# A change to a kernel

A Trainium2 kernel in raw Bass. Each change is traced through the code before it is run; then its result is given, and at the end why.

## The inputs

From the reference program:

~~~python
D_MODEL = 1024
BATCH = 1
SEQ = 512
DEPTH = 1
HEAD_DIM = 64
ROPE_THETA = 10000.0
NORM_EPS = 1e-6
NEG = -1e30
NSA_HEADS = 12
NSA_KV_GROUPS = 3
NSA_HPG = NSA_HEADS // NSA_KV_GROUPS
CMP_BLOCK = 32
CMP_STRIDE = 16
CMP_HIDDEN = 256
SLC_BLOCK = 64
SLC_TOPK = 16
WIN_SIZE = 512
SLC_Q_BLOCK = 64
WIN_Q_BLOCK = 128
DIL_PAIRS = ((128, 1), (512, 4), (2048, 16))
DIL_GROUPS = len(DIL_PAIRS)
DIL_HPG = 4
DIL_HEADS = DIL_GROUPS * DIL_HPG
DIL_NKEYS = max(w // d + 1 for w, d in DIL_PAIRS)
DIL_Q_BLOCK = 128
D_FF = 4 * D_MODEL
Q_A_COLS = NSA_HEADS * HEAD_DIM
KV_A_COLS = NSA_KV_GROUPS * HEAD_DIM
GATE_A_COLS = 3 * NSA_HEADS
QKV_B_COLS = DIL_HEADS * HEAD_DIM
IN_SIZES = (Q_A_COLS, KV_A_COLS, KV_A_COLS, KV_A_COLS, KV_A_COLS, KV_A_COLS, KV_A_COLS,
            GATE_A_COLS, QKV_B_COLS, QKV_B_COLS, QKV_B_COLS, D_MODEL, D_MODEL)
IN_COLS = sum(IN_SIZES)
SPLIT_POINTS = tuple(int(c) for c in np.cumsum(IN_SIZES)[:-1])
DEPTH_2 = 2
DIFF_HEADS = 4
SB_HEADS = 8
def setup_inputs(seed=0):
    out = dict(first_inputs(seed))
    for name, value in second_inputs(seed + 1).items():
        if name != "x":
            out[name + "_2"] = value
    return out
def setup_inputs(seed=0):
    import zlib
    import numpy as np
    out = dict(_drawn_inputs(seed))
    spreads = {}
    factors = {'norm1_g': 8.0,
     'q_norm_a': 8.0,
     'k_norm_cmp': 8.0,
     'k_norm_slc': 8.0,
     'k_norm_win': 8.0,
     'cmp_k_pos': 4.713,
     'q_norm_b': 8.0,
     'k_norm_b': 8.0,
     'norm2_g': 2.931,
     'norm_attn_2': 4.731,
     'b_gate_2': 8.0,
     'diff_lambda_2': 5.814,
     'diff_subln_2': 29.142,
     'norm_ffn_2': 4.293,
     'norm_final_2': 7.961}
    for name, (base, spread) in spreads.items():
        noise = np.random.default_rng([zlib.crc32(name.encode()), seed]).standard_normal(out[name].shape)
        drawn = base * np.exp(spread * noise) if base else spread * noise
        out[name] = __import__('jax').numpy.asarray(drawn.astype(out[name].dtype))
    for name, factor in factors.items():
        out[name] = (out[name] * factor).astype(out[name].dtype)
    return out
~~~

## The kernel

This version passes the check below. Parts that the changes do not touch are left out, as marked.

~~~python
from contextlib import ExitStack
import concourse.bass as bass
from concourse import mybir
F32 = mybir.dt.float32
F32R = mybir.dt.float32r
BF16 = mybir.dt.bfloat16
ALU = mybir.AluOpType
ACT = mybir.ActivationFunctionType
AX_X = mybir.AxisListType.X
P = 128
S = 512
D = 1024
QT = S // P
KT = D // P
HD = 64
HALF = HD // 2
EPS = 1e-6
BANK = 512
NEG = -1e30
CMP_HEADS = 4
LAG_TURN, LAG_OUT = 3, 5
FF2 = 2816
LAYERS = 2
NSA_HEADS, NSA_GROUPS = 12, 3
CMP_N, CMP_PAD, CMP_STRIDE, CMP_LEN = 31, 32, 16, 32
CMP_HID = 256
CMP_COLS = S + 2 * CMP_STRIDE
CMP_ROWS = 2 * (CMP_COLS // CMP_STRIDE) + CMP_PAD
DIL_GROUPS, DIL_HPG = 3, 4
BLK = 4
RAW_RING, SPLIT_RING = 2, 3
BLK_COLS = BLK * BANK
GELU_A, GELU_B = 0.044715, 1.5957691216057308
CAUSAL, BAND, MOD4, MOD4C, MOD16, MOD16C, STRICT = range(7)
N_MASK = 7
(G_QA, G_KC, G_KS, G_KW, G_QB, G_KB) = range(6)
C_COS, C_SIN, C_COSC, C_SINC, C_VALID, C_ID = 0, 256, 512, 576, 640, 641
C_SPREAD = C_ID + P
C_ALL = C_SPREAD + 96
M_ALL = N_MASK * P + QT * CMP_PAD
class Block:
    def __init__(self, pieces, split=True):
        self.pieces, self.split = pieces, split
        self.kts = max(p[5] + p[2] for p in pieces)
        self.width = max(p[6] + p[4] for p in pieces)
class Panel:
    def __init__(self, blocks, width, kts=None, rope=None, turn=False, twice=False, query=False, dest=None, tile0=0,
                 col=0, src=None, up=False, group=0, tiles=0, split_at=None):
        self.blocks, self.width, self.kts = blocks, width, kts
        self.rope, self.turn, self.twice, self.query = rope, turn, twice, query
        self.dest, self.tile0, self.col, self.src = dest, tile0, col, src
        self.up, self.group, self.tiles, self.split_at = up, group, tiles, split_at
def panel(pieces, kts=KT, row=0, **what):
    blocks, k = [], 0
    while k < kts:
        n = min(BLK, kts - k)
        at, ps = 0, []
        for m, c, w in pieces:
            ps.append((m, row + k * P, n, c, w, 0, at))
            at += w
        blocks.append(Block(ps))
        k += n
    return Panel(blocks, at, kts=kts, **what)
def make_plan():
# ... lines 65 to 67 left out
    first = [
        ("norm", [], dict(gain="norm1")),
        ("proj", [
# ... lines 71 to 75 left out
            panel([(w, kw, 192)], rope=G_KW, dest="kw", tile0=0, twice=True),
            panel([(w, kc + 192, 192)], turn=True, dest="cmp_in", tile0=3, twice=True)], dict(who="nsa")),
        ("compress", [Panel([Block([(m, k * 8 * P, 8, 0, CMP_HID, 0, 0)], split=False)
                             for m in ("cmp_k_w1", "cmp_v_w1") for k in range(2)], CMP_HID)], {}),
        ("attend", [], dict(who="nsa")),
        ("turn", [], dict(src="y_nsa", tiles=6, tile0=0)),
        ("proj", [
            *[panel([(w, qb + 256 * n, 256)], rope=G_QB, dest="qb", tile0=2 * n, query=True) for n in range(3)],
            *[panel([(w, kb + 256 * n, 256)], rope=G_KB, dest="kb", tile0=2 * n) for n in range(3)],
            panel([(w, vb, 512)], dest="vb", col=0),
            panel([(w, vb + 512, 256)], dest="vb", col=512)], dict(who="dil")),
        ("attend", [], dict(who="dil")),
        ("turn", [], dict(src="y_dil", tiles=2, tile0=6)),
        ("gates", [panel([(w, gm + 512 * n, 512)]) for n in range(4)], dict(bias=False)),
# ... lines 90 to 97 left out
    layer = [
        ("norm", [], dict(gain="norm_attn")),
        ("proj", [
            panel([(w, 0, 512)], rope=-1, dest="dq", tile0=0, query=True),
            panel([(w, 512, 512)], rope=-1, dest="dk", tile0=0),
            panel([(w, 1024, 512)], dest="dv", col=0)], dict(who="diff")),
        ("attend", [], dict(who="diff")),
        ("subln", [], {}),
        ("turn", [], dict(src="y_diff", tiles=4, tile0=0, gain="subln")),
        ("proj", [
            panel([(w, 1536, 512)], turn=True, dest="dq", tile0=0, query=True),
            panel([(w, 2048, 512)], turn=True, dest="dk", tile0=0),
            panel([(w, 2560, 512)], dest="dv", col=0)], dict(who="stick")),
        ("attend", [], dict(who="stick")),
        ("turn", [], dict(src="y_diff", tiles=4, tile0=4)),
        ("gates", [panel([(w, 3072 + 512 * n, 512)]) for n in range(4)], dict(bias=True)),
# ... lines 114 to 134 left out
def attention_units(who):
    units, sets = [], 0
    for i in range(QT):
        w = (i + 1) * P
        diag = [(i * P, CAUSAL)]
        if who == "nsa":
            for h0 in range(0, NSA_HEADS, CMP_HEADS):
                units.append(dict(i=i, h=h0, br=0, set=sets, slot=0, size=CMP_HEADS, vd=HD, head0=h0, cmp=True,
                                  width=P, j0=0, nj=1))
                sets += 1
            for h0 in range(0, NSA_HEADS, 4):
                for br in range(2):
                    for hh in range(4):
                        units.append(dict(i=i, h=h0 + hh, br=br, set=sets, slot=br * 4 + hh, size=8, vd=HD, head0=h0,
                                          width=w, j0=0, nj=i + 1, masks=diag))
                sets += 1
        if who == "dil":
            for h0 in range(0, DIL_HPG, 2):
                for g in range(DIL_GROUPS):
                    for hh in range(2):
                        j0 = max(0, i - 1) if g == 0 else 0
                        off, own = ((BAND, CAUSAL), (MOD4, MOD4C), (MOD16, MOD16C))[g]
                        units.append(dict(i=i, h=g * DIL_HPG + h0 + hh, br=g, set=sets, slot=g * 2 + hh, size=6, vd=HD,
                                          head0=h0, width=(i + 1 - j0) * P, j0=j0, nj=i + 1 - j0,
                                          masks=[((j - j0) * P, own if j == i else off) for j in range(j0, i + 1)]))
                sets += 1
        if who == "diff":
            for h0 in range(0, 4, 2):
                for hh in range(2):
                    for c in range(2):
                        units.append(dict(i=i, h=(h0 + hh) * 2 + c, br=c, set=sets, slot=hh * 2 + c, size=4, vd=P,
                                          head0=h0, width=w, j0=0, nj=i + 1, masks=diag))
                sets += 1
        if who == "stick":
            for h in range(8):
                units.append(dict(i=i, h=h, br=0, set=sets, slot=h, size=8, vd=HD, head0=0,
                                  width=w, j0=0, nj=i + 1, masks=[(i * P, STRICT)]))
            sets += 1
    sizes = [0] * sets
    for u in units:
        u.setdefault("cmp", False)
        sizes[u["set"]] = 0 if u["cmp"] else 1
    plain = [o for o in range(sets) if sizes[o]]
    for s, u in enumerate(units):
        n = plain.index(u["set"]) if not u["cmp"] else 0
        u["place"] = n % 4
        u["before"] = plain[n - 4] if n >= 4 else None
        u["ends_set"] = s == len(units) - 1 or units[s + 1]["set"] != u["set"]
    return units, sets
def build(nc, A, out):
# ... lines 185 to 207 left out
    def adds(stage):
# ... lines 209 to 224 left out
        if kind == "attend":
            units, sets = attention_units(how["who"])
            n = len(units)
            a.update(scores=n, probs=n, probs_turned=n, pT_act=n // 2, pT_dve=n // 2, outs=n, combined=sets)
            if how["who"] == "stick":
                a.update(stick_scan=n, stick_weights=n)
            else:
                a.update(negmax=n)
            if how["who"] == "nsa":
                a.update(cmp_den=3 * QT)
            if how["who"] == "dil":
                a.update(lse_gap=sets, lse_exp=sets)
            if how["who"] == "diff":
                a.update(lam_dots=1, lam_exps=1)
        if kind == "subln":
# ... lines 240 to 251 left out
        a.update(split_blocks=spl)
        return a
    def turn_tiles(p):
        return p.width // HD if p.twice else p.width // P
# ... lines 256 to 262 left out
    def value(st, name, n, loop):
        v = st[2]["base"].get(name, 0) + n
        return v if loop is None else v + loop * per_layer[name]
    with ExitStack() as ctx:
        def sb(name, shape, dt=F32, scope=ctx):
            return scope.enter_context(nc.sbuf_tensor(name, shape, dt))
        def sem(name):
            return ctx.enter_context(nc.semaphore(name))
# ... lines 271 to 280 left out
        small = sb("small", [P, 192])
# ... lines 282 to 291 left out
        def four(t):
            return [t[:, n, :] for n in range(4)]
# ... lines 294 to 353 left out
        ps = [ctx.enter_context(nc.psum_tensor(f"bank{b}", [P, BANK], F32)) for b in range(8)]
# ... lines 355 to 369 left out
        def staging(st):
            return dict(nsa=(stage_s, stage_t, stage_u), dil=stage_dil, diff=(stage_s, stage_t, stage_u),
                        stick=(None, None, stage_two))[st[2]["who"]]
        def of_blocks(n, scale, loop):
            return n * scale if loop is None else n * scale + loop * (per_layer_blocks * scale)
        def view(ring, slot, b):
            return ring[:, slot, 0:b.kts * b.width].rearrange("p (k n) -> p k n", k=b.kts)
        def raw_direct(b):
            return raw[:, b.raw % RAW_RING, :].rearrange("p (k n) -> p k n", k=8)
# ... lines 379 to 385 left out
        def landing(b, loop):
            return landed_at[b.raw] if loop is None else landed_at[b.raw] + loop * layer_landed[b.raw % RAW_RING]
        split_list = [b for b in blocks if b.split]
        class Splitter:
            def __init__(self, eng, which):
                self.eng, self.which, self.next = eng, which, 0
# ... lines 392 to 408 left out
        def last_block(p):
            return p.blocks[-1].spl
        def bank_count(p, q, loop):
            n = 4 * last_block(p) + q + 1
            return n if loop is None else n + loop * (4 * per_layer_blocks)
        def bank_set(k):
            return 4 * (k % 2)
        CONST_LOADS, MORE_LOADS, LAYER_LOADS = 2, 12, 5
        def gain_col(st):
            return gcol[:, dict(norm1=0, norm2=1, norm_attn=2, norm_ffn=3)[st[2]["gain"]], :]
        def turn_gain(st):
            return (lambda t: sub_col[:, 1:2]) if st[2].get("gain") == "subln" else None
        def bufs(who):
            return dict(nsa=nsa_bufs, dil=dil_bufs, diff=two_bufs, stick=two_bufs)[who]
        def evac(eng, st, loop, units, t, pT, copy, args, name):
            u = units[t]
            eng.wait_ge(sm["probs_turned"], value(st, "probs_turned", t + 1, loop))
            if t >= 4:
                eng.wait_ge(sm["outs"], value(st, "outs", t - 3, loop))
            n = slice(0, u["nj"] * P)
            copy(pT[t % 4][:, n], ps[4 + t % 2][:, n], *args).then_inc(sm[name], 1)
# ... lines 430 to 451 left out
        def _(act):
# ... lines 453 to 476 left out
            def turn(st, loop, hi, tiles, tile0, gain):
                for t in range(tiles):
                    act.wait_ge(sm["turned_ps"], value(st, "turned_ps", t + 1, loop))
                    nc.scalar.activation(hi[:, tile0 + t, :], ps[t % 8][:, :], ACT.Copy,
                                         scale=1.0 if gain is None else gain(t)).then_inc(sm["split_hi"], 1)
# ... lines 482 to 543 left out
                    act.wait_ge(sm["pre_ps"], value(st, "pre_ps", kv + 1, loop))
                    nc.scalar.activation(cmp_pre[0:CMP_ROWS, kv, :], ps[kv][0:CMP_ROWS, 0:CMP_HID],
                                         ACT.Copy).then_inc(sm["pre"], 1)
                    act.wait_ge(sm["gate_arg"], value(st, "gate_arg", kv + 1, loop))
                    nc.scalar.activation(hid_s[:, :], hid_s[:, :], ACT.Sigmoid).then_inc(sm["gate_sig"], 1)
                    if kv == 0:
                        act.wait_ge(sm["mean"], value(st, "mean", 1, loop))
                        nc.scalar.activation(small[0:96, 1:2], small[0:96, 1:2], ACT.Sqrt).then_inc(sm["root"], 1)
                act.wait_ge(sm["turned_ps"], value(st, "turned_ps", 1, loop))
                for n in range(2):
                    r = slice(n * HD, (n + 1) * HD)
                    ins = nc.scalar.activation(kc_T[r, :, n, :],
                                               ps[6][r, 0:96].rearrange("p (g c) -> p g c", g=3), ACT.Copy)
                ins.then_inc(sm["turned"], 1)
                act.wait_ge(sm["cmp_ps"], value(st, "cmp_ps", 2, loop))
                for n in range(CMP_HEADS):
                    r = slice(n * CMP_PAD, (n + 1) * CMP_PAD)
                    ins = nc.scalar.activation(vc[r, :, n, :], ps[5][r, 0:192].rearrange("p (g d) -> p g d", g=3),
                                               ACT.Copy)
                ins.then_inc(sm["cmp_v"], 1)
            def attend(st, loop):
                who = st[2]["who"]
                units, sets = attention_units(who)
                probs, pT, parts = bufs(who)
                if who == "diff":
                    act.wait_ge(col_in, loop * (16 * LAYER_LOADS) + 16 * LAYER_LOADS)
                    act.wait_ge(sm["lam_dots"], value(st, "lam_dots", 1, loop))
                    nc.scalar.activation(small[:, 2:4], small[:, 0:2], ACT.Exp).then_inc(sm["lam_exps"], 1)
                for s in range(len(units) + LAG_OUT):
                    if s < len(units):
                        u = units[s]
                        W, o = u["width"], u["set"]
                        src = ps[s % 4][:, 0:W]
                        if s >= 4:
                            act.wait_ge(sm["probs_turned"], value(st, "probs_turned", s - 3, loop))
                        if who == "stick":
                            if s >= 2:
                                act.wait_ge(sm["stick_scan"], value(st, "stick_scan", s - 1, loop))
                            act.wait_ge(sm["scores"], value(st, "scores", s + 1, loop))
                            nc.scalar.activation(probs[:, s % 4, 0:W], src, ACT.Sigmoid)
                            nc.scalar.activation(stick_rem[:, s % 2, 0:W], src, ACT.Sigmoid,
                                                 scale=-1.0).then_inc(sm["probs"], 1)
                        elif u["cmp"]:
                            act.wait_ge(sm["negmax"], value(st, "negmax", s + 1, loop))
                            nc.scalar.activation(probs[:, s % 4, 0:W], cmp_x[:, u["h"] // CMP_HEADS, :],
                                                 ACT.Exp).then_inc(sm["probs"], 1)
                        else:
                            if u["slot"] == 0 and u["before"] is not None:
                                act.wait_ge(sm["combined"], value(st, "combined", u["before"] + 1, loop))
                            act.wait_ge(sm["negmax"], value(st, "negmax", s + 1, loop))
                            nc.scalar.activation(probs[:, s % 4, 0:W], src, ACT.Exp,
                                                 bias=negmax_t[:, u["place"], u["slot"]:u["slot"] + 1],
                                                 accum_out=den_t[:, u["place"], u["slot"]:u["slot"] + 1]
                                                 ).then_inc(sm["probs"], 1)
                    t = s - LAG_TURN
                    if 0 <= t < len(units) and t % 2 == 0:
                        evac(act, st, loop, units, t, pT, nc.scalar.activation, (ACT.Copy,), "pT_act")
                    if who == "dil" and s >= 2 and s - 2 < len(units) and units[s - 2]["ends_set"]:
                        o = units[s - 2]["set"]
                        act.wait_ge(sm["lse_gap"], value(st, "lse_gap", o + 1, loop))
                        nc.scalar.activation(small[:, 0:6], small[:, 0:6], ACT.Exp).then_inc(sm["lse_exp"], 1)
            def subln(st, loop):
                act.wait_ge(sm["mean"], value(st, "mean", 1, loop))
                nc.scalar.activation(small[:, 16:32], small[:, 16:32], ACT.Sqrt).then_inc(sm["root"], 1)
            def gates(st, loop):
                for k, p in enumerate(st[1]):
                    spl.upto(st, last_block(p) + SPLIT_RING, loop)
                    for q in range(4):
                        act.wait_ge(products, bank_count(p, q, loop))
                        t = 4 * k + q
                        nc.scalar.activation(gate_T[:, t, :], ps[bank_set(k) + q][:, :], ACT.Sigmoid,
                                             bias=bgate[:, t:t + 1] if st[2]["bias"] else 0.0
                                             ).then_inc(sm["gated"], 1)
            def mix(st, loop):
                for k, p in enumerate(st[1]):
                    spl.upto(st, last_block(p) + SPLIT_RING, loop)
                    for q in range(2):
                        t = 2 * k + q
                        act.wait_ge(sm["mixed"], value(st, "mixed", t + 1, loop))
                        nc.scalar.activation(h_hi[:, t, :], part_a[:, t % 2, :],
                                             ACT.Copy).then_inc(sm["split_hi"], 1)
            def add(st, loop):
                for p in st[1]:
                    spl.upto(st, last_block(p) + SPLIT_RING, loop)
# ... lines 628 to 684 left out
        def _(pool):
# ... lines 686 to 710 left out
            def attend(st, loop):
                units, _ = attention_units("stick")
                probs = bufs("stick")[0]
                for s, u in enumerate(units):
                    W = u["width"]
                    pool.wait_ge(sm["stick_scan"], value(st, "stick_scan", s + 1, loop))
                    nc.gpsimd.tensor_tensor(probs[:, s % 4, 0:W - 1], probs[:, s % 4, 0:W - 1],
                                            stick_after[:, s % 2, 1:W], ALU.mult).then_inc(sm["stick_weights"], 1)
            def mix(st, loop):
                for t in range(8):
                    pool.wait_ge(sm["parts"], value(st, "parts", t + 1, loop))
                    nc.gpsimd.tensor_tensor(part_a[:, t % 2, :], part_a[:, t % 2, :], part_b[:, t % 2, :],
                                            ALU.add).then_inc(sm["mixed"], 1)
                    pool.wait_ge(sm["split_hi"], value(st, "split_hi", t + 1, loop))
                    nc.gpsimd.tensor_tensor(h_lo[:, t, :], part_a[:, t % 2, :], h_hi[:, t, :].bitcast(F32),
                                            ALU.subtract).then_inc(sm["split_lo"], 1)
            def ffn(st, loop):
                t = 0
                for p in st[1]:
                    if not p.up:
                        continue
                    for q in range(p.tiles):
                        pool.wait_ge(sm["split_hi"], value(st, "split_hi", t + 1, loop))
                        nc.gpsimd.tensor_tensor(m_lo[:, p.tile0 + q, :], hid_m[:, t % 2, :],
                                                m_hi[:, p.tile0 + q, :].bitcast(F32),
                                                ALU.subtract).then_inc(sm["split_lo"], 1)
                        t += 1
            def stage(st, loop):
                f = dict(proj=proj, attend=attend, mix=mix, ffn=ffn).get(st[0])
                if f and not (st[0] == "attend" and st[2]["who"] != "stick") and not (st[0] == "proj" and st[2]["who"] == "stick"):
                    f(st, loop)
                    pool.drain().then_inc(stage_end, 1)
                else:
                    pool.sem_inc(stage_end, 1)
                pool.wait_ge(sm["stage_end"], value(st, "stage_end", 4, loop))
# ... lines 746 to 775 left out
        def _(dve):
            spl = Splitter(dve, "lo")
            def turn(st, loop, hi, lo, tiles, tile0, gain):
                for t in range(tiles):
                    dve.wait_ge(sm["split_hi"], value(st, "split_hi", t + 1, loop))
                    nc.vector.scalar_tensor_tensor(lo[:, tile0 + t, :], ps[t % 8][:, :],
                                                   1.0 if gain is None else gain(t),
                                                   hi[:, tile0 + t, :].bitcast(F32), ALU.mult,
                                                   ALU.subtract).then_inc(sm["split_lo"], 1)
# ... lines 785 to 917 left out
            def combine(st, loop, who, u, half):
# ... lines 919 to 923 left out
                w = small[:, 16:24]
                if who == "dil" and half == 0:
                    dve.drain()
                    nc.vector.tensor_reduce(small[:, 8:10], nm[:, 0:6].rearrange("p (g h) -> p h g", g=3), AX_X,
# ... lines 928 to 934 left out
                dve.wait_ge(sm["outs"], value(st, "outs", u["at"] + 1, loop))
                if who == "stick":
                    nc.vector.tensor_copy(y_two[:, i, :], bank[:, :]).then_inc(sm["combined"], 1)
                    return
                if who == "nsa":
                    gate = g_nsa[:, i, :].rearrange("p (h b) -> p b h", b=3)
                    nc.vector.reciprocal(small[:, 8:8 + n], den[:, 0:n])
# ... lines 942 to 950 left out
                    nc.vector.tensor_tensor(w.rearrange("p (b h) -> p b h", b=2),
                                            small[:, 8:16].rearrange("p (b h) -> p b h", b=2),
                                            gate[:, 1:3, h0:h0 + 4], ALU.mult)
                if who == "dil":
                    dve.wait_ge(sm["lse_exp"], value(st, "lse_exp", o + 1, loop))
                    nc.vector.tensor_tensor(small[:, 24:30], small[:, 0:6], den[:, 0:6], ALU.mult)
# ... lines 957 to 962 left out
                    nc.vector.tensor_tensor(w[:, 0:6].rearrange("p (g h) -> p g h", g=3),
                                            small[:, 0:6].rearrange("p (g h) -> p g h", g=3),
                                            small[:, 32:34].unsqueeze(1).to_broadcast([P, 3, 2]), ALU.mult)
                if who == "diff":
                    nc.vector.reciprocal(w[:, 0:4], den[:, 0:4])
                    dve.drain()
# ... lines 969 to 972 left out
                nc.vector.tensor_tensor(parts[:, 0:cols].rearrange("p (n d) -> p n d", n=n),
                                        bank[:, 0:cols].rearrange("p (n d) -> p n d", n=n),
                                        w[:, 0:n].unsqueeze(2).to_broadcast([P, n, u["vd"]]),
                                        ALU.mult).then_inc(sm["combined"], 1)
                dve.drain()
                if who == "diff":
                    pr = parts[:, 0:512].rearrange("p (h c d) -> p h c d", h=2, c=2)
                    nc.vector.tensor_tensor(y_two[:, i, h0 * P:(h0 + 2) * P].rearrange("p (h d) -> p h d", h=2),
                                            pr[:, :, 0, :], pr[:, :, 1, :], ALU.add)
                    return
                if who == "nsa":
                    y = y_nsa[:, i, h0 * HD:(h0 + 4) * HD]
                    for br in range(2):
                        nc.vector.tensor_tensor(y, y, parts[:, 256 * br:256 * br + 256], ALU.add)
                        dve.drain()
                    return
                y = y_dil[:, i, h0 * HD:(h0 + 2) * HD]
                nc.vector.tensor_tensor(y, parts[:, 0:128], parts[:, 128:256], ALU.add)
                dve.drain()
                nc.vector.tensor_tensor(y, y, parts[:, 256:384], ALU.add)
            def attend(st, loop):
                who = st[2]["who"]
                units, sets = attention_units(who)
                pT = bufs(who)[1]
                for s, u in enumerate(units):
                    u["at"] = s
                if who == "diff":
                    dve.wait_ge(col_in, loop * (16 * LAYER_LOADS) + 16 * LAYER_LOADS)
                    lam = lam_in[:, :].rearrange("p (a b d) -> p a b d", a=2, b=2)
                    prod = bufs(who)[2][:, 0:2 * HD].rearrange("p (a d) -> p a d", a=2)
                    nc.vector.tensor_tensor(prod, lam[:, :, 0, :], lam[:, :, 1, :], ALU.mult)
                    dve.drain()
                    nc.vector.tensor_reduce(small[:, 0:2], prod, AX_X, ALU.add).then_inc(sm["lam_dots"], 1)
                    dve.wait_ge(sm["lam_exps"], value(st, "lam_exps", 1, loop))
                    nc.vector.tensor_tensor(sub_col[:, 3:4], small[:, 3:4], small[:, 2:3], ALU.subtract)
                    dve.drain()
                    nc.vector.tensor_tensor(sub_col[:, 2:3], sub_col[:, 3:4], lam_init[:, 0:1], ALU.subtract)
                    nc.vector.tensor_tensor(sub_col[:, 1:2], sub_col[:, 0:1], lam_init[:, 1:2], ALU.mult)
                    dve.drain()
                for s in range(len(units) + LAG_OUT + 1):
                    if s < len(units):
                        u = units[s]
                        W, o = u["width"], u["set"]
                        if who == "stick":
                            dve.wait_ge(sm["probs"], value(st, "probs", s + 1, loop))
                            if s >= 2:
                                dve.wait_ge(sm["stick_weights"], value(st, "stick_weights", s - 1, loop))
                            rem = stick_rem[:, s % 2, 0:W][:, ::-1]
                            nc.vector.tensor_tensor_scan(stick_after[:, s % 2, 0:W][:, ::-1], rem, rem, 1.0,
                                                         ALU.mult, ALU.min).then_inc(sm["stick_scan"], 1)
                        elif u["cmp"]:
                            dve.wait_ge(sm["scores"], value(st, "scores", s + 1, loop))
                            maps = ps[s % 4][:, 0:W].rearrange("p (h c) -> p h c", c=CMP_PAD)
                            g = u["h"] // CMP_HEADS
                            nm = small[:, 80 + CMP_HEADS * g:80 + CMP_HEADS * (g + 1)]
                            nc.vector.tensor_reduce(nm, maps, AX_X, ALU.max, negate=True)
                            dve.drain()
                            nc.vector.tensor_tensor(cmp_x[:, g, :].rearrange("p (h c) -> p h c", c=CMP_PAD), maps,
                                                    nm.unsqueeze(2).to_broadcast([P, CMP_HEADS, CMP_PAD]),
                                                    ALU.add).then_inc(sm["negmax"], 1)
                        else:
                            dve.wait_ge(sm["scores"], value(st, "scores", s + 1, loop))
                            nc.vector.tensor_reduce(negmax_t[:, u["place"], u["slot"]:u["slot"] + 1], ps[s % 4][:, 0:W],
                                                    AX_X, ALU.max, negate=True).then_inc(sm["negmax"], 1)
                    if 1 <= s <= len(units) and units[s - 1]["cmp"]:
                        u = units[s - 1]
                        dve.wait_ge(sm["probs"], value(st, "probs", s, loop))
                        nc.vector.tensor_reduce(small[:, 64 + u["h"]:64 + u["h"] + CMP_HEADS],
                                                bufs(who)[0][:, (s - 1) % 4, 0:u["width"]].rearrange(
                                                    "p (h c) -> p h c", c=CMP_PAD), AX_X,
                                                ALU.add).then_inc(sm["cmp_den"], 1)
                    t = s - LAG_TURN
                    if 0 <= t < len(units) and t % 2 == 1:
                        evac(dve, st, loop, units, t, pT, nc.vector.tensor_copy, (), "pT_dve")
                    if who == "dil" and 0 <= s - 1 < len(units) and units[s - 1]["ends_set"]:
                        combine(st, loop, who, units[s - 1], 0)
                    c = s - LAG_OUT - 1
                    if 0 <= c < len(units) and units[c]["ends_set"]:
                        combine(st, loop, who, units[c], 1)
            def subln(st, loop):
                sq = bufs("diff")[0][:, :, :].rearrange("p a b -> p (a b)")
                y = y_two[:, :, :].rearrange("p i n -> p (i n)")
                nc.vector.tensor_tensor(sq, y, y, ALU.mult)
                dve.drain()
                nc.vector.tensor_reduce(small[:, 0:16], sq.rearrange("p (n d) -> p n d", d=P), AX_X, ALU.add)
                dve.drain()
                nc.vector.tensor_scalar(small[:, 16:32], small[:, 0:16], 1.0 / P, EPS, ALU.mult,
                                        ALU.add).then_inc(sm["mean"], 1)
                dve.wait_ge(sm["root"], value(st, "root", 1, loop))
                nc.vector.reciprocal(small[:, 32:48], small[:, 16:32])
                dve.drain()
                y3 = y.rearrange("p (n d) -> p n d", d=P)
                nc.vector.tensor_tensor(y3, y3, small[:, 32:48].unsqueeze(2).to_broadcast([P, 16, P]),
                                        ALU.mult).then_inc(sm["roped"], 1)
            def gates(st, loop):
                for p in st[1]:
                    spl.upto(st, last_block(p) + SPLIT_RING, loop)
            def mix(st, loop):
                for k, p in enumerate(st[1]):
                    spl.upto(st, last_block(p) + SPLIT_RING, loop)
                    dve.wait_ge(products, bank_count(p, 3, loop))
                    for q in range(2):
                        t = 2 * k + q
                        if t >= 2:
                            dve.wait_ge(sm["split_lo"], value(st, "split_lo", t - 1, loop))
                        nc.vector.tensor_tensor(part_a[:, t % 2, :], ps[bank_set(k) + q][:, :], gate_T[:, t, :],
                                                ALU.mult)
                        nc.vector.tensor_tensor(part_b[:, t % 2, :], ps[bank_set(k) + 2 + q][:, :],
                                                gate_T[:, 8 + t, :], ALU.mult).then_inc(sm["parts"], 1)
            def add_panel(st, k, p, loop):
                for i in range(QT):
                    dve.wait_ge(products, bank_count(p, i, loop))
                    xs = x_sb[:, i, p.col:p.col + BANK]
                    nc.vector.tensor_tensor(xs, xs, ps[bank_set(k) + i][:, :], ALU.add).then_inc(sm["added"], 1)
            def add(st, loop):
                for k, p in enumerate(st[1]):
                    spl.upto(st, last_block(p) + SPLIT_RING, loop)
                    add_panel(st, k, p, loop)
# ... lines 1091 to 1146 left out
        def _(pe):
            def turn(st, loop, src, tiles):
                for t in range(tiles):
                    if t >= 8:
                        pe.wait_ge(sm["split_lo"], value(st, "split_lo", t - 7, loop))
                    for i in range(QT):
                        ins = nc.tensor.transpose(ps[t % 8][:, i * P:(i + 1) * P], src[:, i, t * P:(t + 1) * P], ident)
                    ins.then_inc(sm["turned_ps"], 1)
            def turn_normed(st, loop):
                for i in range(QT):
                    pe.wait_ge(sm["scaled"], value(st, "scaled", i + 1, loop))
                    for t in range(KT):
                        ins = nc.tensor.matmul(ps[t][:, i * P:(i + 1) * P], x_sb[:, i, t * P:(t + 1) * P],
                                               root_diag[:, i, :], start=True, stop=True)
                        if i == QT - 1:
                            ins.then_inc(sm["turned_ps"], 1)
# ... lines 1163 to 1181 left out
            def gemm(st, p, base, x_hi, x_lo, natural, loop):
                k_at = 0
                for b in p.blocks:
                    if p is st[1][0] and st[2]["follows"] in ("norm", "mix"):
                        pe.wait_ge(sm["split_lo"], value(st, "split_lo", k_at + b.kts - KT, loop))
                        if st[2]["follows"] == "mix":
                            pe.wait_ge(sm["parts"], value(st, "parts", -2, loop))
                    if st[0] == "ffn" and not p.up:
                        pe.wait_ge(sm["split_lo"], value(st, "split_lo", p.tiles_before + k_at + b.kts, loop))
                    pe.wait_ge(w_lo_ready, of_blocks(b.spl + 1, 1, loop))
                    multiply(p, b, k_at, base, x_hi, x_lo, natural, loop)
                    k_at += b.kts
# ... lines 1194 to 1234 left out
                def pre(kv, half):
                    b = b0[2 * kv + half]
                    pe.wait_ge(landed[b.raw % RAW_RING], landing(b, loop))
                    w = raw_direct(b)
                    for k in range(8):
                        kt = half * 8 + k
                        c = 3 * kv * CMP_COLS + 2 * kt
                        ins = nc.tensor.matmul(ps[kv][0:CMP_ROWS, 0:CMP_HID],
                                               tokens[:, c:c + CMP_STRIDE * (CMP_ROWS - 1) + 1:CMP_STRIDE],
                                               w[:, k, :], start=kt == 0, stop=kt == 15)
                    ins.then_inc(direct_used, 1)
                def spread(kv):
                    pe.wait_ge(sm["pre"], value(st, "pre", kv + 1, loop))
                    for ht in range(2):
                        ins = nc.tensor.matmul(ps[2 + kv][:, ht * 96:ht * 96 + 96],
                                               cmp_pre[0:CMP_ROWS, kv, ht * P:(ht + 1) * P],
                                               tables[0:CMP_ROWS, C_SPREAD:C_SPREAD + 96], start=True, stop=True)
                    ins.then_inc(sm["hidden_ps"], 1)
# ... lines 1253 to 1271 left out
                        for ht in range(2):
                            ins = nc.tensor.matmul(ps[5][copy * CMP_PAD:(copy + 1) * CMP_PAD, g * HD:(g + 1) * HD],
                                                   hid_h[:, 1, ht * 96 + g * 32:ht * 96 + g * 32 + 32],
                                                   w2_sb[:, 1, ht, :], start=ht == 0, stop=ht == 1)
                ins.then_inc(sm["cmp_ps"], 1)
            def operands(who, u):
                i, h, br = u["i"], u["h"], u["br"]
                r = slice(HD * (h % 2), HD * (h % 2) + HD)
                n, kn = slice(i * P, (i + 1) * P), slice(u["j0"] * P, (i + 1) * P)
                if who == "nsa":
                    g = h // (NSA_HEADS // NSA_GROUPS)
                    q = dest["qa"][r, h // 2, n]
                    k = dest["ks" if br == 0 else "kw"][r, g, kn]
                    c = 192 * br + g * HD
                    return q, k, lambda j: v_nsa[:, j, c:c + HD]
                if who == "dil":
                    return (dest["qb"][r, h // 2, n], dest["kb"][r, h // 2, kn],
                            lambda j: v_dil[:, j, h * HD:(h + 1) * HD])
                c = (h // 2) * P if who == "diff" else h * HD
                return dest["dq"][r, h // 2, n], dest["dk"][r, h // 2, kn], lambda j: v_two[:, j, c:c + u["vd"]]
            def attend(st, loop):
                who = st[2]["who"]
                units, sets = attention_units(who)
                probs, pT, _ = bufs(who)
                for s in range(len(units) + LAG_OUT):
                    if s < len(units):
                        u = units[s]
                        pair = (s, s + 1) if u["slot"] % 2 == 0 and not u["cmp"] else (s,) if u["cmp"] else ()
                        if pair and pair[-1] >= 4:
                            pe.wait_ge(sm["probs"], value(st, "probs", pair[-1] - 3, loop))
                        if u["cmp"]:
                            m0 = N_MASK * P + u["i"] * CMP_PAD
                            nc.tensor.matmul(ps[s % 4][:, 0:u["width"]].rearrange("p (h c) -> p h c", c=CMP_PAD),
                                             ident_b[:, :], masks[:, m0:m0 + CMP_PAD].unsqueeze(1).to_broadcast(
                                                 [P, CMP_HEADS, CMP_PAD]), start=True, stop=False)
                            for n in range(CMP_HEADS // 2):
                                ins = nc.tensor.matmul(ps[s % 4][:, 2 * n * CMP_PAD:2 * (n + 1) * CMP_PAD],
                                                       dest["qa"][:, u["h"] // 2 + n, u["i"] * P:(u["i"] + 1) * P],
                                                       kc_T[:, u["h"] // CMP_HEADS, :, :].rearrange("p a c -> p (a c)"),
                                                       start=False, stop=n == CMP_HEADS // 2 - 1)
                            ins.then_inc(sm["scores"], 1)
                        elif pair:
                            for r in pair:
                                q, k, _v = operands(who, units[r])
                                nc.tensor.matmul(ps[r % 4][:, 0:u["width"]], q, k, start=True, stop=False)
                            for r in pair:
                                for n, (c, m) in enumerate(u["masks"]):
                                    ins = nc.tensor.matmul(ps[r % 4][:, c:c + P], ident_b[:, :],
                                                           masks[:, m * P:(m + 1) * P],
                                                           start=False, stop=n == len(u["masks"]) - 1)
                                ins.then_inc(sm["scores"], 1)
                    t = s - LAG_TURN
                    if 0 <= t < len(units):
                        u = units[t]
                        if who == "stick":
                            pe.wait_ge(sm["stick_weights"], value(st, "stick_weights", t + 1, loop))
                        else:
                            pe.wait_ge(sm["probs"], value(st, "probs", t + 1, loop))
                        if t >= 2:
                            if t % 2:
                                pe.wait_ge(sm["pT_dve"], value(st, "pT_dve", t // 2, loop))
                            else:
                                pe.wait_ge(sm["pT_act"], value(st, "pT_act", t // 2, loop))
                        for j in range(u["nj"]):
                            ins = nc.tensor.transpose(ps[4 + t % 2][:, j * P:(j + 1) * P],
                                                      probs[:, t % 4, j * P:(j + 1) * P], ident)
                        ins.then_inc(sm["probs_turned"], 1)
                    v = s - LAG_OUT
                    if 0 <= v < len(units):
                        u = units[v]
                        if u["cmp"]:
                            pe.wait_ge(sm["cmp_den"], value(st, "cmp_den", u["i"] * 3 + u["h"] // CMP_HEADS + 1, loop))
                        if v % 2:
                            pe.wait_ge(sm["pT_dve"], value(st, "pT_dve", v // 2 + 1, loop))
                        else:
                            pe.wait_ge(sm["pT_act"], value(st, "pT_act", v // 2 + 1, loop))
                        if u["slot"] == 0 and u["set"] >= 2:
                            pe.wait_ge(sm["combined"], value(st, "combined", u["set"] - 1, loop))
                        if u["cmp"]:
                            ins = nc.tensor.matmul(ps[6 + u["set"] % 2][:, 0:CMP_HEADS * HD], pT[v % 4][:, 0:P],
                                                   vc[:, u["h"] // CMP_HEADS, :, :].rearrange("p h d -> p (h d)"),
                                                   start=True, stop=True)
                        else:
                            values = operands(who, u)[2]
                            o = ps[6 + u["set"] % 2][:, u["slot"] * u["vd"]:(u["slot"] + 1) * u["vd"]]
                            for j in range(u["nj"]):
                                ins = nc.tensor.matmul(o, pT[v % 4][:, j * P:(j + 1) * P], values(u["j0"] + j),
                                                       start=j == 0, stop=j == u["nj"] - 1)
                        ins.then_inc(sm["outs"], 1)
            def gates(st, loop):
                for k, p in enumerate(st[1]):
                    if k >= 2:
                        pe.wait_ge(sm["gated"], value(st, "gated", 4 * (k - 1), loop))
                    gemm(st, p, bank_set(k), h_hi, h_lo, False, loop)
# ... lines 1366 to 1390 left out
            def add(st, loop):
                for k, p in enumerate(st[1]):
                    gemm(st, p, bank_set(k), h_hi, h_lo, True, loop)
# ... lines 1394 to 1428 left out
def shape_tables():
# ... lines 1430 to 1432 left out
    def cos_sin(pos):
        ang = pos.astype(np.float32)[:, None] * inv[None, :]
        c, s = np.cos(ang), np.sin(ang)
        return np.concatenate([c, c], 1), np.concatenate([-s, s], 1)
# ... lines 1437 to 1442 left out
    tables[0:96, C_COSC:C_COSC + HD] = np.tile(c, (3, 1))
    tables[0:96, C_SINC:C_SINC + HD] = np.tile(s, (3, 1))
# ... lines 1445 to 1460 left out
    return dict(tables=tables, masks=masks, lam_inits=lam)
_INS = ("x norm1_g w_in q_norm_a k_norm_cmp k_norm_slc k_norm_win cmp_k_pos cmp_k_w1 cmp_k_w2 cmp_v_pos cmp_v_w1 "
        "cmp_v_w2 q_norm_b k_norm_b w_o_a w_o_b w_out norm2_g w_up w_down norm_attn_2 w_in_2 b_gate_2 diff_lambda_2 "
        "diff_subln_2 w_o_diff_2 w_o_sb_2 w_out_2 norm_ffn_2 w_ffn_in_2 w_ffn_out_2 norm_final_2").split()
def kernel(**inputs):
    import numpy as _np
    import concourse.bacc as _bacc
    from concourse.bass_utils import run_bass_kernel_spmd as _run
    nc = _bacc.Bacc("TRN2", target_bir_lowering=False, num_devices=1)
    arrays = {f"in_{n}": _np.ascontiguousarray(inputs[n]) for n in _INS}
    arrays.update({f"in_{n}": a for n, a in shape_tables().items()})
    aps = {n[3:]: nc.dram_tensor(n, a.shape, F32, kind="ExternalInput").ap() for n, a in arrays.items()}
    out = nc.dram_tensor("out", (1, S, D), F32, kind="ExternalOutput").ap()
    build(nc, aps, out)
    r = _run(nc, [arrays], core_ids=[0])
    return r.results[0]["out"]
~~~

## The check

Each version is built for the chip and then run in the instruction-level simulator with its race detector on. The run must end, and the outputs must be finite and agree with the reference within bounds. A version can fail by a data race, a semaphore race, a deadlock, NaN or inf, wrong values, a read of memory that it has not written, or a refusal by the build. The simulator fills memory that was never written with NaN and refuses most reads of bytes that still belong to an earlier tile. The race detector takes semaphore waits and drains, with what follows from them, as order. Queue order serves between TensorE's matmuls and transposes, except in the row-tile case below; on another engine it does not order a compute instruction's write after an earlier compute instruction's read, whatever the distance. It also counts as data races, when nothing orders them, two engines on one PSUM bank and 32-partition quadrant, reads included; two matmuls from different row tiles of one tiling mode into one bank and quadrant; and two Pool instructions in which different Q7 cores both read or both write the same 16 partitions, the cores being counted from each operand's start partition. A wait on an engine's compute instruction covers its earlier compute instructions. Most reads of SBUF or PSUM bytes last written under another tensor's name are refused, padding included.

## Change 1, to the kernel above

~~~diff
--- before.py
+++ after.py
@@ -18,7 +18,7 @@
 BANK = 512
 NEG = -1e30
 CMP_HEADS = 4
-LAG_TURN, LAG_OUT = 3, 5
+LAGS = dict(nsa=(4, 6), dil=(3, 5), diff=(4, 6), stick=(4, 6))
 FF2 = 2816
 LAYERS = 2
 NSA_HEADS, NSA_GROUPS = 12, 3
@@ -563,13 +563,14 @@
                 ins.then_inc(sm["cmp_v"], 1)
             def attend(st, loop):
                 who = st[2]["who"]
+                lag_turn, lag_out = LAGS[who]
                 units, sets = attention_units(who)
                 probs, pT, parts = bufs(who)
                 if who == "diff":
                     act.wait_ge(col_in, loop * (16 * LAYER_LOADS) + 16 * LAYER_LOADS)
                     act.wait_ge(sm["lam_dots"], value(st, "lam_dots", 1, loop))
                     nc.scalar.activation(small[:, 2:4], small[:, 0:2], ACT.Exp).then_inc(sm["lam_exps"], 1)
-                for s in range(len(units) + LAG_OUT):
+                for s in range(len(units) + lag_out):
                     if s < len(units):
                         u = units[s]
                         W, o = u["width"], u["set"]
@@ -595,7 +596,7 @@
                                                  bias=negmax_t[:, u["place"], u["slot"]:u["slot"] + 1],
                                                  accum_out=den_t[:, u["place"], u["slot"]:u["slot"] + 1]
                                                  ).then_inc(sm["probs"], 1)
-                    t = s - LAG_TURN
+                    t = s - lag_turn
                     if 0 <= t < len(units) and t % 2 == 0:
                         evac(act, st, loop, units, t, pT, nc.scalar.activation, (ACT.Copy,), "pT_act")
                     if who == "dil" and s >= 2 and s - 2 < len(units) and units[s - 2]["ends_set"]:
@@ -992,6 +993,7 @@
                 nc.vector.tensor_tensor(y, y, parts[:, 256:384], ALU.add)
             def attend(st, loop):
                 who = st[2]["who"]
+                lag_turn, lag_out = LAGS[who]
                 units, sets = attention_units(who)
                 pT = bufs(who)[1]
                 for s, u in enumerate(units):
@@ -1009,7 +1011,7 @@
                     nc.vector.tensor_tensor(sub_col[:, 2:3], sub_col[:, 3:4], lam_init[:, 0:1], ALU.subtract)
                     nc.vector.tensor_tensor(sub_col[:, 1:2], sub_col[:, 0:1], lam_init[:, 1:2], ALU.mult)
                     dve.drain()
-                for s in range(len(units) + LAG_OUT + 1):
+                for s in range(len(units) + lag_out + 1):
                     if s < len(units):
                         u = units[s]
                         W, o = u["width"], u["set"]
@@ -1041,12 +1043,12 @@
                                                 bufs(who)[0][:, (s - 1) % 4, 0:u["width"]].rearrange(
                                                     "p (h c) -> p h c", c=CMP_PAD), AX_X,
                                                 ALU.add).then_inc(sm["cmp_den"], 1)
-                    t = s - LAG_TURN
+                    t = s - lag_turn
                     if 0 <= t < len(units) and t % 2 == 1:
                         evac(dve, st, loop, units, t, pT, nc.vector.tensor_copy, (), "pT_dve")
                     if who == "dil" and 0 <= s - 1 < len(units) and units[s - 1]["ends_set"]:
                         combine(st, loop, who, units[s - 1], 0)
-                    c = s - LAG_OUT - 1
+                    c = s - lag_out - 1
                     if 0 <= c < len(units) and units[c]["ends_set"]:
                         combine(st, loop, who, units[c], 1)
             def subln(st, loop):
@@ -1291,9 +1293,10 @@
                 return dest["dq"][r, h // 2, n], dest["dk"][r, h // 2, kn], lambda j: v_two[:, j, c:c + u["vd"]]
             def attend(st, loop):
                 who = st[2]["who"]
+                lag_turn, lag_out = LAGS[who]
                 units, sets = attention_units(who)
                 probs, pT, _ = bufs(who)
-                for s in range(len(units) + LAG_OUT):
+                for s in range(len(units) + lag_out):
                     if s < len(units):
                         u = units[s]
                         pair = (s, s + 1) if u["slot"] % 2 == 0 and not u["cmp"] else (s,) if u["cmp"] else ()
@@ -1320,7 +1323,7 @@
                                                            masks[:, m * P:(m + 1) * P],
                                                            start=False, stop=n == len(u["masks"]) - 1)
                                 ins.then_inc(sm["scores"], 1)
-                    t = s - LAG_TURN
+                    t = s - lag_turn
                     if 0 <= t < len(units):
                         u = units[t]
                         if who == "stick":
@@ -1336,7 +1339,7 @@
                             ins = nc.tensor.transpose(ps[4 + t % 2][:, j * P:(j + 1) * P],
                                                       probs[:, t % 4, j * P:(j + 1) * P], ident)
                         ins.then_inc(sm["probs_turned"], 1)
-                    v = s - LAG_OUT
+                    v = s - lag_out
                     if 0 <= v < len(units):
                         u = units[v]
                         if u["cmp"]:
~~~

### Trace

**Step 1, hunks in order.**
- Constants: `LAG_TURN, LAG_OUT = 3, 5` becomes `LAGS`, with (4, 6) for nsa, diff and stick, and (3, 5) for dil.
- ScalarE `attend`: loop length `len(units) + lag_out`; `t = s - lag_turn` for the even-unit `evac` (banks 4/5 to `pT`, semaphore `pT_act`).
- VectorE `attend`: loop length, `t` for odd `evac` (`pT_dve`), `c = s - lag_out - 1` for `combine` (banks 6/7, `small`, `combined`).
- TensorE `attend`: loop length, `t` for the transposes (`probs` ring of 4, banks 4/5, `probs_turned`), `v` for the value matmuls (`pT` ring of 4, banks 6/7, `outs`).

No shape, buffer, semaphore or wait threshold changes. Pool's `attend` uses no lag.

**Step 2, names.** Each of the three functions binds `lag_turn, lag_out = LAGS[who]` before its loop. `who` takes nsa, dil, diff or stick, all keys. Every printed use of the old names is replaced; whether a left-out line uses one cannot be seen. For dil the numbers are the old ones, so only the other three need tracing.

**Step 3, loop ends.** With n units and (4, 6): the ScalarE loop ends at s = n+5, the last `evac` at s = n+3. The VectorE loop ends at s = n+6, giving c = n-1, the last combine. TensorE ends at s = n+5, giving v = n-1. All n units pass through every phase, so `probs_turned`, `pT_act`, `pT_dve`, `outs` and `combined` reach the totals in `adds`, and the bases of later stages stay right.

**Step 4, the probs ring of four with lag 4.** Does ScalarE need slot s % 4 before TensorE frees it, closing a cycle? ScalarE at s waits `probs_turned` ≥ s-3, i.e. unit s-4 transposed. TensorE now transposes unit s-4 in its own step s. Before that, in step s, it issues scores of (s, s+1) after `probs` ≥ `pair[-1] - 3` = s-2, i.e. unit s-3 exponentiated.
- s = 4 (diff): TensorE needs `probs` ≥ 2 (units 0 and 1). ScalarE does units 0..3 with no ring wait. TensorE issues scores 4 and 5, then transposes unit 0 after `probs` ≥ 1. ScalarE unit 4 then sees `probs_turned` ≥ 1.
- s = 20: TensorE needs unit 17's probs, which need unit 13 transposed, at TensorE step 17. That lies behind it.
- An odd slot issues no scores. A cmp unit waits `probs` ≥ s-3, weaker still.

ScalarE step s leans on TensorE step s, and that leans on ScalarE no later than step s-3 for scores and s-4 for transposes. Lag 4 is the full ring, but no cycle.

**Step 5, banks 4/5 and pT.** TensorE at s transposes t = s-4 after the evac of t-2, which its engine does at step t-2+4 = s-2. For t = 6 (s = 10): `pT_act` ≥ 3, units 0, 2, 4; unit 4 leaves at ScalarE step 8. That evac waits `outs` ≥ 1, unit 0, at TensorE step 6. In general evac t at step t+4 needs `outs` ≥ t-3, unit t-4, at TensorE step t+2. The value matmul v at step v+6 needs evac v at step v+4. Each points backwards. The evac waits on `probs_turned` for data, and the transposes wait on the copied-out bank, so no bank 4/5 collision opens.

**Step 6, banks 6/7 and combine.** Does a short cmp set deadlock? In nsa each i has three one-unit sets, then three of eight. The tightest case: slot 0 of set k at unit v, where set k-1 has one unit, so set k-2 ended at c = v-2. TensorE waits `combined` at step v+6; VectorE combines c at step c+7 = v+5. To get there VectorE needs `scores` of unit v+5 (TensorE step ≤ v+5), `probs` of unit v+4 if cmp (ScalarE step v+4, unit v transposed at TensorE step v+4), evac v+1 (TensorE step v+5), and `outs` of c (TensorE step v+4). All precede TensorE's stop. Example: v = 2, TensorE step 8 waits for set 0, combined at VectorE step 7 after `outs` ≥ 1 from TensorE step 6. With eight-unit or four-unit sets the distance is longer. The bank is only rewritten after that wait, whose instruction reads it or follows its reads.

**Step 7, score banks 0–3.** Rewriting bank s % 4 needs unit s-4's readers finished. `probs` ≥ s-2 for a pair covers both units' predecessors; ScalarE's probs come after `negmax`, VectorE's read. For cmp, VectorE reads the bank and ScalarE reads `cmp_x`, again behind `negmax`. The same waits separate K=64 row-tile matmuls of units s-4 and s in one bank. None depends on the lag.

**Step 8, cmp_den reading probs.** VectorE at s reads slot (s-1) % 4; ScalarE overwrites it at unit s+3. `probs_turned` alone would not order that VectorE read. But ScalarE also waits `negmax` ≥ s+4, incremented by VectorE's step s+3, queued later, and a wait covers the engine's earlier instructions. Closed by `act.wait_ge(sm["negmax"], ...)`. The value matmul waits `cmp_den` for v, made at VectorE step v+1, well before TensorE step v+6.

**Step 9, statistics.** `negmax_t` and `den_t` have four places. In diff, the set starting at s reuses the place of the set ended at s-13, combined at VectorE step s-6; ScalarE waits `combined` for `u["before"]`. NSA sets are larger. VectorE's rewrite of `negmax_t` follows a `scores` wait, which follows TensorE's `probs` wait covering the old bias read.

**Step 10, VectorE neighbours.** The Trainium skill warns that program order does not make a VectorE read-after-write safe. Within a step, evac t and combine c keep the distance t - c = 3, as lag_out + 1 - lag_turn is 3 in both versions; only the negmax or scan before them is one unit later. It does not touch `small[:, 8:24]` or `parts`. In nsa, cmp combines now fall in steps base+7..9, still plain-unit steps, so no cmp reduction interleaves. Plain combines carry `dve.drain()` after the multiply; the cmp-specific lines of `combine` are left out and are not judged.

**Step 11, stick with Pool.** Pool scales `probs[:, s % 4, ...]` in place after `stick_scan`. TensorE waits `stick_weights` ≥ t+1 before transposing; ScalarE rewrites the slot only after `probs_turned` ≥ s-3. At s = 9: unit 5 is transposed at TensorE step 9 after `stick_weights` ≥ 6. ScalarE unit 9 waits for that and for `stick_scan` ≥ 8 (units 0..7). Scan 7 needs `stick_weights` ≥ 6, Pool unit 5, which needs scan 5. Nothing there needs a later TensorE step. Pool's read and write are thus between ScalarE's two writes.

**Step 12, weighing.** No fault was followed to a failure. The riskiest new access is ScalarE's write of `probs[:, s % 4]` at the full ring distance; it is closed by `act.wait_ge(sm["probs_turned"], value(st, "probs_turned", s - 3, loop))`, met by transposes that TensorE reaches in step s without needing ScalarE's step s. The semaphores keep their single producers and totals. The residual risk is a left-out line using the old names or the cmp part of `combine`. The forecast is a pass.

Verdict before the run: it passes the check (chance of passing: 92 in 100).

### Result

The version passed the check.

## Why change 1 passed

A near version failed with a data race:

~~~text
RaceCondition: Single-core race (core 0)
READ(small) without proper synchronization with prior op WRITE(small) which is DVE instruction #479, but this READ is only synchronized with DVE instructions through #478.
Prior Instruction I-5751 : DVE TensorTensor out=[dt.float32@small_set:[[192, 128], [1, 6]]] in=[dt.float32@small_set+8:[[192, 128], [0, 3], [1, 2]], dt.float32@negmax_t_set+8:[[32, 128], [1, 6]]] op=AluOpType.subtract  update:S[lse_gap]++1
Current Instruction I-5754 : DVE TensorTensor wait:S[lse_exp]>=1 out=[dt.float32@small_set+24:[[192, 128], [1, 6]]] in=[dt.float32@small_set:[[192, 128], [1, 6]], dt.float32@den_t_set:[[32, 128], [1, 6]]] op=AluOpType.mult 
~~~

From that version to this one (the hunks that bear on the fault; 7 others are left out):

~~~diff
--- before.py
+++ after.py
@@ -19,5 +19,5 @@
 NEG = -1e30
 CMP_HEADS = 4
-LAG_TURN, LAG_OUT = 4, 6
+LAGS = dict(nsa=(4, 6), dil=(3, 5), diff=(4, 6), stick=(4, 6))
 FF2 = 2816
 LAYERS = 2
@@ -993,4 +994,5 @@
             def attend(st, loop):
                 who = st[2]["who"]
+                lag_turn, lag_out = LAGS[who]
                 units, sets = attention_units(who)
                 pT = bufs(who)[1]
@@ -1042,10 +1044,10 @@
                                                     "p (h c) -> p h c", c=CMP_PAD), AX_X,
                                                 ALU.add).then_inc(sm["cmp_den"], 1)
-                    t = s - LAG_TURN
+                    t = s - lag_turn
                     if 0 <= t < len(units) and t % 2 == 1:
                         evac(dve, st, loop, units, t, pT, nc.vector.tensor_copy, (), "pT_dve")
                     if who == "dil" and 0 <= s - 1 < len(units) and units[s - 1]["ends_set"]:
                         combine(st, loop, who, units[s - 1], 0)
-                    c = s - LAG_OUT - 1
+                    c = s - lag_out - 1
                     if 0 <= c < len(units) and units[c]["ends_set"]:
                         combine(st, loop, who, units[c], 1)
~~~

The place where the deeper lags could most easily have broken is `small[:, 0:6]` in the dil attention, which has one copy for all sets. `combine(..., 0)` writes a set's gaps there, ScalarE turns them into exponentials in place, and `combine(..., 1)` reads them. Each dil set has 6 units, so set 0 ends at unit 5 and set 1 at unit 11.

Half 0 of set 1 runs at VectorE step 12. With `LAG_OUT` of 6, `c = s - LAG_OUT - 1` puts half 1 of set 0 at step 12 too, and the half-0 call stands first in the loop body. With `dil=(3, 5)`, half 1 of set 0 runs at step 11, before the overwrite.

The message shows this. I-5751 reads `negmax_t_set+8`, place 1, thus set 1, writes `small` and increments `lse_gap`. I-5754 waits `lse_exp` >= 1, set 0, and reads `small` with place 0 of `den_t`. The rule comes from the code: half 1 must come before the next set's half 0. Under the passing numbers the half-0 `dve.drain()` also follows half 1's reads. The other three kinds never run half 0, and their waits point backwards.

On a chip. No chip run of this version is shown, and a pass in the simulator leaves that open.

The trace in hindsight. Step 2 decided it: "For dil the numbers are the old ones" closes the real risk by inertness, but the trace never says why dil had to keep them; its riskiest access is the `probs` ring instead.

Step 4 is false in "no later than step s-3 for scores and s-4 for transposes". At lag 4 the transposes of even t wait `pT_act` ≥ t // 2, whose last evac, unit t-2, runs at ScalarE step s-2; step 5's figures show this. The dependence still points backwards.

Step 3 also misplaces "the last `evac` at s = n+3" in the ScalarE loop. The nsa, diff and stick stages have an even number of units (108, 32 and 32), so unit n-1 is odd and its evac at s = n+3 is VectorE's. ScalarE's last evac is unit n-2, at s = n+2. The totals are unaffected.

The pass settles for the checker the doubts on left-out uses of the old names and on the cmp part of `combine`, which steps 2, 10 and 12 left open.

To carry over. When a pipeline's lag is deepened, compare each single-copy scratch buffer's write-to-last-read distance with the spacing of its next write; if both fall in one loop step, the order of the calls in the body decides which comes first, and off TensorE the overwrite still needs a wait or a drain after the last read.
